# A change to a kernel

A Trainium2 kernel in raw Bass. Each change is traced through the code before it is run; then its result is given, and at the end why.

## The inputs

From the reference program:

~~~python
D_MODEL = 1024
BATCH = 1
SEQ = 4096
DEPTH = 1
DEC_BATCH = 8
DEC_SEQ = 16
PAST_LEN = 1024
CHUNK = 64
SSD_WIDTH = D_MODEL // 2
SSD_HEAD_DIM = 64
SSD_HEADS = SSD_WIDTH // SSD_HEAD_DIM
SSD_GROUPS = 2
SSD_HEADS_PER_GROUP = SSD_HEADS // SSD_GROUPS
SSD_STATE = 128
CONV_WIDTH = 4
CONV_DIM = SSD_WIDTH + 2 * SSD_GROUPS * SSD_STATE
GMLP_WIDTH = D_MODEL - SSD_WIDTH
GMLP_GROUPS = 8
GMLP_GROUP_DIM = GMLP_WIDTH // GMLP_GROUPS
GMLP_CHUNK = 128
IN_PROJ = SSD_WIDTH + CONV_DIM + SSD_HEADS + 2 * GMLP_WIDTH
N_EXPERT_GROUPS = 4
EXPERTS_PER_GROUP = 8
N_EXPERTS = N_EXPERT_GROUPS * EXPERTS_PER_GROUP
TOP_K_IN_GROUP = 2
D_EXPERT = 256
MOE_BLOCK = 128
EPS = 1e-6
kernel_name = "hybrid_ssd_gmlp_hmoe_stream_step"
~~~

The reference program's inputs, by name, type and shape:

~~~text
x_prompt: float32 [1, 4096, 1024]
x_sample: float32 [8, 16, 1024]
cache_conv: float32 [1, 8, 3, 1024]
state_ssm: float32 [1, 8, 8, 64, 128]
norm1_g: float32 [1, 1024]
w_in: float32 [1, 1024, 2568]
conv_w: float32 [1, 4, 1024]
conv_b: float32 [1, 1024]
dt_bias: float32 [1, 8]
a_log: float32 [1, 8]
d_skip: float32 [1, 8]
ssm_norm_g: float32 [1, 512]
ln_v_g: float32 [1, 512]
ln_v_b: float32 [1, 512]
w_spatial: float32 [1, 8, 128, 128]
b_spatial: float32 [1, 8, 128]
w_out: float32 [1, 1024, 1024]
norm2_g: float32 [1, 1024]
w_router_group: float32 [1, 1024, 4]
b_router_group: float32 [1, 4]
w_router_expert: float32 [1, 1024, 32]
b_router_expert: float32 [1, 32]
w_gate: float32 [1, 32, 1024, 256]
w_up: float32 [1, 32, 1024, 256]
w_down: float32 [1, 32, 256, 1024]
final_norm_g: float32 [1024]
~~~

## The kernel

This version passes the check below. Parts that the changes do not touch are left out, as marked.

~~~python
from contextlib import ExitStack
import concourse.bass as bass
from concourse import mybir
F32 = mybir.dt.float32
I32 = mybir.dt.int32
U32 = mybir.dt.uint32
ALU = mybir.AluOpType
ACT = mybir.ActivationFunctionType
AX = mybir.AxisListType
P = 128
D = 1024
KD = D // P
SEQ = 4096
NP = SEQ // P
NT = NP + 1
T = NT * P
SB, SL = 8, 16
H, HD = 8, 64
G, N = 2, 128
W = H * HD
CD = W + 2 * G * N
CB = CD // P
CW = 4
INP = W + CD + H + 2 * W
COL_Z, COL_X, COL_DT, COL_GU, COL_GV = 0, W, W + CD, W + CD + H, W + CD + H + W
# ... lines 26 to 31 left out
R_SG = R_BSP + H
R_BSS = R_SG + W // P
NROW = R_BSS + H
# ... lines 35 to 52 left out
        self.before, self.per_turn = self.base + self.n, per_turn
# ... lines 54 to 58 left out
def after(eng, sem, n):
    if isinstance(n, int) and n <= 0:
        return
    eng.wait_ge(sem, n)
DVE_TURN, POOL_TURN = 102, 32
def build(nc, x_prompt, x_sample, cache_conv, state_ssm, norm1_g, w_in, conv_w, conv_b, dt_bias, a_log,
# ... lines 65 to 68 left out
    with ctx:
# ... lines 70 to 80 left out
        arena = sb("arena", [P, ARENA])
# ... lines 82 to 84 left out
        tri = sb("tri", [P, P])
        stri = sb("stri", [P, P])
        tri_s = sb("tri_s", [P, P])
# ... lines 88 to 97 left out
        small_b = sb("small_b", [P, 3 * H])
        dtb_b, alog_b, dsk_b = (small_b[:, k * H:(k + 1) * H] for k in range(3))
        aneg_b = sb("aneg_b", [P, H])
        rb_b = sb("rb_b", [P, NR])
        wr_sb = sb("wr_sb", [P, KD, NR])
        wsT = sb("wsT", [P, H, P])
# ... lines 104 to 115 left out
        zz = [sb("zz", [P, W])] * 2
        gv = sb("gv", [P, W])
        dec = sb("dec", [P, H, P])
# ... lines 119 to 126 left out
        h2 = sb("h2", [P, D])
        rows = h2[0:NROW, 0:P]
        iota_i = ycat[:, 0:NR + 1 + NBLK].bitcast(I32)
        dt_t = sb("dt_t", [P, H])
        adt = sb("adt", [P, H])
        dtw = sb("dtw", [P, 8, H])
        e_in = sb("e_in", [P, 3 * H])
        e_out = sb("e_out", [P, 3 * H])
# ... lines 135 to 149 left out
        picks = sb("picks", [P, NT, 6])
        pend_i = sb("pend_i", [P, NE], I32)
        tab = sb("tab", [P, 3, NBLK], I32)
        rowpos = sb("rowpos", [P, NT, 2], I32)
# ... lines 154 to 157 left out
        PB = [ps(f"PB{u}", [P, 512]) for u in range(2)]
# ... lines 159 to 161 left out
        MB = ps("MB", [P, 512])
        dt_p, acs_p, tot_p = MB[:, 0:H], MB[:, H:2 * H], MB[:, 2 * H:3 * H]
# ... lines 164 to 166 left out
        names = """started consts w_scaled eout_a cols_full cols_out ws_full ws_out states_zero
            xsq_ready xr_ready x_scaled xT_full xT_out
            proj0 proj1 proj_gv proj_gu proj_z xbc0_out xbc1_out gv_out gu_out z_out
            xbcT_full xbcT_out halo_saved conv_done zs_ready xc_ready cb_done xb_full xb_out
            dt_done dt_read lg_read cb_read rank_read dtneg_ready dtexp_ready dtrec_ready dt_ready trid_ready acs_done bcast_done
            ein_ready eout_ready seg_done decay_ready dec_ready xw_ready
            mixed_done bn_ready vr_ready v_ready ycat_hi
            ydiag_done yoff_done states_done state_ready gated_ready ysq_ready yr_ready ycat_ready
            ycT_full ycT_out out0 out1 x2_half x2_ready x2sq_ready x2r_ready h2_ready
            h2T_full h2T_out logits_done gexin_ready gexout_ready pick_ready rank_done slots_ready
            smp_zero smp_cache_T smp_cache_out smp_ws_T smp_ws_out smp_st_T smp_st_out smp_masks smp_dec_full
            smp_dec_out smp_new stateT_full stateT_out
# ... lines 179 to 188 left out
        smp_cache_loaded, smp_st_loaded, smp_ws_loaded = sem("smp_cache_loaded"), sem("smp_st_loaded"), sem("smp_ws_loaded")
# ... lines 190 to 203 left out
        def at_tile(tiles, t):
            if isinstance(t, int):
                return tiles[t, :, :]
            return tiles[bass.ds(t, 1), :, :].rearrange("a p d -> (a p) d")
        def input_tile(t):
            if isinstance(t, int) and t == NP:
# ... lines 210 to 221 left out
        wsT_s = take(H * P).rearrange("p (h t) -> p h t", h=H)
        ws_nat = take(H * P).rearrange("p (h t) -> p h t", h=H)
# ... lines 224 to 234 left out
        pickk = take(2 * NT).rearrange("p (t a) -> p t a", a=2)
        pos_t = take(2 * NT * NE).rearrange("p (t e) -> p t e", e=NE)
# ... lines 237 to 245 left out
        class Turn:
            def __init__(self, j, u):
                self.j, self.u = j, u
                self.i = 2 * j + u
                n = self.i if isinstance(self.i, int) else None
                self.first, self.sample, self.end = n == 0, n == NP, n == NT
                self.prev = not self.first
                self.next, self.next2, self.next3 = (n is None or n + k <= NP for k in (1, 2, 3))
        def over_tiles(eng, turn, steps=None, per_turn=0):
            turn(Turn(0, 0))
            turn(Turn(0, 1))
            last = NP // 2 - 2
# ... lines 258 to 266 left out
            for i in range(2 * last, NT + 1):
                turn(Turn(i // 2, i % 2))
        def transpose8(pe, src, waits, done):
            for b in range(2):
                for sm, n in waits(b):
                    after(pe, s[sm], n)
                for k in range(4):
                    mm = nc.tensor.transpose(TB[b][:, k, :], src(4 * b + k), ident[:])
                mm.then_inc(s[done], 1)
        def block_of(t):
            return lambda c: t[:, c * P:(c + 1) * P]
        def project(pe, u, out, col, n, done, waits):
            for sm, v in waits:
                pe.wait_ge(s[sm], v)
            for k in range(KD):
                mm = nc.tensor.matmul(out, hT[u][:, k, :], w_in_sb[:, k, col:col + n], start=k == 0, stop=k == KD - 1)
            mm.then_inc(s[done], 1)
        def pe_turn(pe, tn):
# ... lines 285 to 289 left out
            if tn.sample:
                pe_sample_setup(pe)
            before = (lambda b: [("xT_out", 3 + b)]) if tn.first else \
                (lambda b: [("smp_st_out", SB - 1 + b)]) if tn.sample else (lambda b: [("ycT_out", 2 * i - 1 + b)])
            transpose8(pe, block_of(xbc), lambda b: [(f"xbc{b}_out", i + 1)] + before(b), "xbcT_full")
            cum, tot = (tri_s, blk_s) if tn.sample else (tri, ones)
            pe.wait_ge(s["dt_ready"], i + 1)
            pe.wait_ge(s["dt_read"], i + 1)
            nc.tensor.matmul(acs_p, cum[:], adt[:], start=True, stop=True)
            nc.tensor.matmul(tot_p, tot[:], adt[:], start=True, stop=True).then_inc(s["acs_done"], 1)
            pe.wait_ge(s["trid_ready"], i + 1)
            pe.wait_ge(s["state_ready"], i + 1)
            if tn.sample:
                pe.wait_ge(s["smp_cache_out"], 2)
            for b in range(2):
                mm = nc.tensor.matmul(SS[:, b, :], tot[:], flat(dec[:, half(b), :]), start=True, stop=True)
            mm.then_inc(s["bcast_done"], 1)
            if tn.next:
# ... lines 308 to 317 stand in the diff
            for b in range(2):
                pe.wait_ge(*((s["xbcT_out"], 1 + b) if tn.first else (s["h2T_out"], 2 * i - 1 + b)))
                for k in range(4 - 2 * b):
                    mm = nc.tensor.transpose(TB[b][:, k, :], xc[:, 4 * b + k, :], ident[:])
                mm.then_inc(s["xb_full"], 1)
            if tn.next:
# ... lines 324 to 330 stand in the diff
                pe.wait_ge(s["ws_out"], 2)
            ws = wsT_s if tn.sample else wsT
            for h in range(H):
                c = slice(h * HD, (h + 1) * HD)
                mm = nc.tensor.matmul(PB[0][:, c], ws[:, h, :], gv[:, c], start=True, stop=True)
# ... lines 336 to 338 left out
            after(pe, s["gated_ready"], i)
            for h in range(H):
                c = slice(h * HD, (h + 1) * HD)
                mm = nc.tensor.matmul(YB[:, c], dec[:, h, :], xdt[:, c], start=True, stop=True)
            mm.then_inc(s["ydiag_done"], 1)
            if tn.sample:
                pe_sample_states(pe)
            else:
                for g in range(G):
                    c = slice(g * 256, (g + 1) * 256)
                    mm = nc.tensor.matmul(SS[:, 0, c], xc[:, 6 + g, :], state[:, c], start=True, stop=True)
                mm.then_inc(s["yoff_done"], 1)
                for g in range(G):
                    c = slice(g * 256, (g + 1) * 256)
                    mm = nc.tensor.matmul(SS[:, 1, c], btok[:, g * N:(g + 1) * N], xw[:, c], start=True, stop=True)
# ... lines 354 to 369 stand in the diff
            for b in range(2):
                if tn.next:
                    pe.wait_ge(s[("gu_out", "z_out")[b]], i + 2)
                else:
                    pe.wait_ge(*((s["ycat_hi"], i + 1) if b == 0 else (s["x2_half"], 2 * i)))
                for k in range(KD):
# ... lines 376 to 392 stand in the diff
            pe.wait_ge(smp_cache_loaded, 16)
            pe.wait_ge(s["state_ready"], NP + 1)
            R = SB * (CW - 1)
            for c in range(CB):
                mm = nc.tensor.transpose(SS[:, c // 4, (c % 4) * R:(c % 4 + 1) * R], cache_sb[0:R, c * P:(c + 1) * P],
# ... lines 398 to 400 left out
            transpose8(pe, lambda c: ws_nat[:, c, :], lambda b: [("ycT_out", 2 * NP - 1 + b)], "smp_ws_T")
# ... lines 402 to 407 left out
        def pe_sample_states(pe):
            pe.wait_ge(s["smp_masks"], 3)
            pe.wait_ge(s["smp_st_out"], SB)
            pe.wait_ge(s["seg_done"], NP + 1)
            for g in range(G):
                for q in range(SB):
# ... lines 414 to 420 stand in the diff
            for n in range(8):
                after(pe, s["smp_new"], n)
# ... lines 423 to 429 stand in the diff
                if k == 0:
                    mm.then_inc(s["dn_full"], 1)
            mm.then_inc(s["stateT_full"], 1)
        def pe_phase1(pe):
            pe.wait_ge(s["consts"], 1)
            pe.wait_ge(s["x_scaled"], 1)
            transpose8(pe, block_of(x_in[0]), lambda b: [], "xT_full")
# ... lines 437 to 444 left out
            transpose8(pe, block_of(x_in[1]), lambda b: [("xT_out", 1 + b)], "xT_full")
            pe.wait_ge(s["w_scaled"], 1)
            project(pe, 0, PB[0][:, :], COL_X, 512, "proj0", [("xT_out", 2)])
            project(pe, 0, PB[1][:, :], COL_X + 512, 512, "proj1", [])
            project(pe, 0, PB[0][:, :], COL_GU, 512, "proj_gu", [("xbc0_out", 1)])
            project(pe, 0, PB[1][:, :], COL_GV, 512, "proj_gv", [("xbc1_out", 1)])
            project(pe, 0, dt_p, COL_DT, H, "dt_done", [("cols_out", 1)])
            project(pe, 0, PB[1][:, :], COL_Z, 512, "proj_z", [("gv_out", 1)])
            pe.wait_ge(s["ws_out"], 2)
            over_tiles(pe, lambda tn: pe_turn(pe, tn))
        def act_turn(act, tn):
# ... lines 456 to 460 left out
            if tn.sample:
                act_sample_setup(act)
            for b in range(2):
                act.wait_ge(s["xbcT_full"], 2 * i + 1 + b)
                if tn.sample:
                    for k in range(4):
                        ins = nc.scalar.activation(xT_s[:, 4 * b + k, :, CW - 1:],
                                                   TB[b][:, k, :].rearrange("p (q l) -> p q l", q=SB), ACT.Copy)
                else:
                    act.wait_ge(s["halo_saved"], i + 1)
                    ins = nc.scalar.activation(xT[:, half(b), CW - 1:], TB[b][:, :, :], ACT.Copy)
                ins.then_inc(s["xbcT_out"], 1)
            act.wait_ge(s["z_out"], i + 1)
            nc.scalar.activation(zz[u][:, :], zz[u][:, :], ACT.Silu).then_inc(s["zs_ready"], 1)
            if tn.next:
                act.wait_ge(s["proj0"], i + 2)
                if isinstance(i, int) and i == NP - 1:
                    act.wait_ge(convp_stored, 16)
                nc.scalar.activation(xbc[:, 0:512], PB[0][:, :], ACT.Copy).then_inc(s["xbc0_out"], 1)
            act.wait_ge(s["conv_done"], i + 1)
            nc.scalar.activation(xc[:, :, :], xc[:, :, :], ACT.Silu).then_inc(s["xc_ready"], 1)
            act.wait_ge(s["ein_ready"], i + 1)
# ... lines 483 to 485 left out
            nc.scalar.activation(dec[:, :, :], dec[:, :, :], ACT.Exp).then_inc(s["decay_ready"], 1)
            if tn.prev:
                act_h2T(act, i)
            act.wait_ge(s["xb_full"], 2 * i + 1)
            after(act, s["gated_ready"], i)
            nc.scalar.activation(xtok[:, :], flat(TB[0][:, :, :]), ACT.Copy).then_inc(s["xb_out"], 1)
            act.wait_ge(s["xb_full"], 2 * i + 2)
            after(act, s["states_done"], i)
            nc.scalar.activation(btok[:, :], flat(TB[1][:, 0:2, :]), ACT.Copy).then_inc(s["xb_out"], 1)
            if tn.next:
                act.wait_ge(s["proj1"], i + 2)
                nc.scalar.activation(xbc[:, 512:], PB[1][:, :], ACT.Copy).then_inc(s["xbc1_out"], 1)
            if tn.prev:
# ... lines 499 to 502 left out
            if tn.sample:
                act.wait_ge(s["smp_dec_full"], 1)
                nc.scalar.activation(st_dec, sd_p, ACT.Exp).then_inc(s["smp_dec_out"], 1)
            act.wait_ge(s["gated_ready"], i + 1)
            for g in range(G):
                c = slice(g * 256, (g + 1) * 256)
                ins = nc.scalar.activation(tmp[:, c], yb[:, c], ACT.Square, accum_out=sq[:, 2 + g:3 + g])
            ins.then_inc(s["ysq_ready"], 1)
            if tn.next:
                act.wait_ge(s["proj_gv"], i + 2)
                act.wait_ge(s["mixed_done"], i + 1)
# ... lines 514 to 521 stand in the diff
                act.wait_ge(s["dtneg_ready"], i + 2)
                nc.scalar.activation(dtw[:, 2, :], dtw[:, 1, :], ACT.Exp).then_inc(s["dtexp_ready"], 1)
            for b in range(2):
# ... lines 525 to 530 stand in the diff
            nc.scalar.activation(h2[:, :], x_res[u][:, :], ACT.Square, accum_out=sq[:, 1:2]).then_inc(s["x2sq_ready"], 1)
        def act_xsq(act, j, u):
            act.wait_ge(x_loaded[u], 16 * (j + 1))
            nc.scalar.activation(flat(hT[u][:, :, :]), x_in[u][:, :], ACT.Square, accum_out=sq[:, 0:1]).then_inc(s["xsq_ready"], 1)
        def act_xT(act, t, u):
            for b in range(2):
                act.wait_ge(s["xT_full"], 2 * t + 1 + b)
                nc.scalar.activation(hT[u][:, half(b), :], TB[b][:, :, :], ACT.Copy).then_inc(s["xT_out"], 1)
        def act_h2T(act, i):
            for b in range(2):
                act.wait_ge(s["h2T_full"], 2 * i - 1 + b)
                nc.scalar.activation(tT[:, half(b), :], TB[b][:, :, :], ACT.Copy).then_inc(s["h2T_out"], 1)
        def act_sample_setup(act):
            R = SB * (CW - 1)
            act.wait_ge(s["smp_cache_T"], 1)
            for b in range(2):
                for k in range(4):
                    ins = nc.scalar.activation(xT_s[:, 4 * b + k, :, 0:CW - 1],
                                               SS[:, b, k * R:(k + 1) * R].rearrange("p (q l) -> p q l", q=SB), ACT.Copy)
                ins.then_inc(s["smp_cache_out"], 1)
            for q in range(SB):
                act.wait_ge(s["smp_st_T"], q + 1)
                nc.scalar.activation(st_T[:, q, :], flat(TB[q % 2][:, :, :]), ACT.Copy).then_inc(s["smp_st_out"], 1)
        def act_end(act):
            act_h2T(act, NT)
            act.wait_ge(s["gexin_ready"], NT)
            nc.scalar.activation(gexo[:, :], gex[:, :], ACT.Exp).then_inc(s["gexout_ready"], 1)
            act.wait_ge(s["stateT_full"], 1)
            nc.scalar.activation(tmp[:, :], YB[:, :], ACT.Copy).then_inc(s["stateT_out"], 1)
        def act_phase1(act):
# ... lines 561 to 568 left out
            nc.scalar.activation(xbc[:, 0:512], PB[0][:, :], ACT.Copy).then_inc(s["xbc0_out"], 1)
            act.wait_ge(s["proj1"], 1)
            nc.scalar.activation(xbc[:, 512:], PB[1][:, :], ACT.Copy).then_inc(s["xbc1_out"], 1)
            act.wait_ge(s["proj_gu"], 1)
            nc.scalar.activation(gu[0][:, :], PB[0][:, :], ACT.Gelu_apprx_tanh).then_inc(s["gu_out"], 1)
            act.wait_ge(s["proj_gv"], 1)
            nc.scalar.activation(gv[:, :], PB[1][:, :], ACT.Gelu_apprx_tanh).then_inc(s["gv_out"], 1)
            act.wait_ge(s["dtneg_ready"], 1)
            nc.scalar.activation(dtw[:, 2, :], dtw[:, 1, :], ACT.Exp).then_inc(s["dtexp_ready"], 1)
            act.wait_ge(s["proj_z"], 1)
            nc.scalar.activation(zz[0][:, :], PB[1][:, :], ACT.Copy).then_inc(s["z_out"], 1)
            over_tiles(act, lambda tn: act_turn(act, tn))
        V = nc.vector
        def per_head(ap):
            return ap.rearrange("p (h a) -> p h a", a=1).broadcast_to([P, H, HD])
        def heads(ap):
            return ap.rearrange("p (h d) -> p h d", h=H)
        def dve_turn(dve, st, tn):
            i, j, u = tn.i, tn.j, tn.u
            v = 1 - u
            if tn.end:
                dve_route(dve, st, NT)
                dve_slots(dve, st, NT)
                return
            if tn.sample:
                for b in range(2):
                    dve.wait_ge(s["smp_ws_T"], b + 1)
                    V.tensor_tensor(wsT_s[:, half(b), :], TB[b][:, :, :], over(tri_s, 4), ALU.mult).then_inc(s["smp_ws_out"], 1)
            dve.wait_ge(s["xbcT_out"], 2 * (i + 1))
            tap = cols[:, R_CW:R_CW + CW * CB].rearrange("p (w b) -> p w b", w=CW)
            for w in range(CW - 1, -1, -1):
                for c in range(CB):
                    if tn.sample:
# ... lines 602 to 612 left out
            V.tensor_copy(xT[:, :, 0:CW - 1], xT[:, :, P:]).then_inc(s["halo_saved"], 1)
            dve.wait_ge(s["acs_done"], i + 1)
            st.link(V.tensor_copy(e_in[:, 0:2 * H], MB[:, H:3 * H]))
            V.tensor_tensor(e_in[:, 2 * H:], e_in[:, H:2 * H], e_in[:, 0:H], ALU.subtract).then_inc(s["ein_ready"], 1)
            dve.wait_ge(s["bcast_done"], i + 1)
            for h in range(H):
# ... lines 619 to 626 stand in the diff
            dve.wait_ge(s["cb_read"], i + 1)
            dve.wait_ge(s["decay_ready"], i + 1)
            for g in range(G):
                ins = V.tensor_tensor(dec[:, half(g), :], dec[:, half(g), :],
                                      cbm[:, g:g + 1, :].broadcast_to([P, 4, P]), ALU.mult)
            ins.then_inc(s["dec_ready"], 1)
            dve.wait_ge(s["xb_out"], 2 * (i + 1))
            dve.wait_ge(s["eout_ready"], i + 1)
            st.link(V.tensor_tensor(heads(xdt[:, :]), heads(xtok[:, :]), per_head(dt_t[:, :]), ALU.mult))
            V.tensor_tensor(heads(xw[:, :]), heads(xdt[:, :]), per_head(e_out[:, 2 * H:]), ALU.mult).then_inc(s["xw_ready"], 1)
            st.inc(V.tensor_tensor(heads(yb[:, :]), heads(xtok[:, :]), per_head(dsk_b), ALU.mult))
# ... lines 638 to 644 stand in the diff
            b0 = R_BSS if tn.sample else R_BSP
            st.link(V.tensor_tensor(heads(tmp[:, :]), heads(PB[0][:, :]), per_head(cols[:, b0:b0 + H]), ALU.add))
            V.tensor_tensor(ycat[:, W:], tmp[:, :], gu[u][:, :], ALU.mult).then_inc(s["ycat_hi"], 1)
            dve.wait_ge(s["ydiag_done"], i + 1)
            dve.wait_ge(s["ycat_hi"], i + 1)
            st.inc(V.tensor_tensor(yb[:, :], yb[:, :], YB[:, :], ALU.add))
            dve.wait_ge(s["yoff_done"], i + 1)
            st.link(V.tensor_tensor(heads(tmp[:, :]), heads(SS[:, 0, :]), per_head(e_out[:, 0:H]), ALU.mult))
            st.link(V.tensor_tensor(yb[:, :], yb[:, :], tmp[:, :], ALU.add))
            dve.wait_ge(s["zs_ready"], i + 1)
            V.tensor_tensor(yb[:, :], yb[:, :], zz[u][:, :], ALU.mult).then_inc(s["gated_ready"], 1)
            if tn.sample:
                dve_sample_states(dve, st)
            else:
# ... lines 659 to 672 stand in the diff
                dve.wait_ge(s[f"out{b}"], i + 1)
                V.tensor_tensor(x_res[u][:, c], x_res[u][:, c], PB[b][:, :], ALU.add).then_inc(s["x2_half"], 1)
            dve.wait_ge(s["x2_half"], 2 * (i + 1))
            dve.wait_ge(s["x2r_ready"], i + 1)
            V.scalar_tensor_tensor(out=h2[:, :], in0=x_res[u][:, :], scalar=rs[:, 1:2], in1=g2_b[:, :],
                                   op0=ALU.mult, op1=ALU.mult).then_inc(s["h2_ready"], 1)
        def over(mask, n):
            return mask[:, :].rearrange("p (a t) -> p a t", a=1).broadcast_to([P, n, P])
# ... lines 681 to 683 left out
        def dve_v(dve, st, t):
            dve.wait_ge(s["gv_out"], t + 1)
            st.inc(V.bn_stats(bn6[:, :], gv[:, :]))
            st.wait()
            if not isinstance(t, int):
# ... lines 689 to 694 left out
        def dve_dt(dve, st, t):
            dve.wait_ge(s["dt_done"], t + 1)
            V.tensor_tensor(dtw[:, 0, :], dt_p, dtb_b, ALU.add).then_inc(s["dt_read"], 1)
            dve.wait_ge(s["dt_read"], t + 1)
            V.scalar_tensor_tensor(out=dtw[:, 1, :], in0=dtw[:, 0, :], scalar=-1.0, in1=dtw[:, 0, :],
                                   op0=ALU.mult, op1=ALU.min).then_inc(s["dtneg_ready"], 1)
            dve.wait_ge(s["dtexp_ready"], t + 1)
            st.link(V.tensor_scalar(dtw[:, 3, :], dtw[:, 2, :], 2.0, None, ALU.add))
            V.reciprocal(dtw[:, 4, :], dtw[:, 3, :]).then_inc(s["dtrec_ready"], 1)
# ... lines 704 to 709 left out
        def dve_route(dve, st, i):
            dve.wait_ge(s["logits_done"], i)
            V.tensor_tensor(lgs[:, :], lg_p, rb_b[:, :], ALU.add).then_inc(s["lg_read"], 1)
            dve.wait_ge(s["lg_read"], i)
            gbest, gkey, b1, k1, b2, k2 = (rt[:, c:c + 1] for c in range(6))
            gone = rt[:, 12:16]
            first_max(st, lgs[:, 0:NG], NG, iota_g[:, :], gbest, gkey, eqt[:, 0:NG], gone)
            st.inc(V.tensor_scalar(gex[:, 0:NG], lgs[:, 0:NG], gbest, None, ALU.subtract))
            st.link(V.tensor_scalar(gone, gone, -1.0, BIG, ALU.add, ALU.mult))
            st.link(V.tensor_tensor(em[:, :].rearrange("p (g e) -> p g e", g=NG), lgs[:, NG:].rearrange("p (g e) -> p g e", g=NG),
                                    gone.rearrange("p (g a) -> p g a", a=1).broadcast_to([P, NG, EG]), ALU.add))
            first_max(st, em[:, :], NE, iota_e[:, :], b1, k1, eqt[:, :], oh[:, 0, :])
            st.link(V.scalar_tensor_tensor(out=em[:, :], in0=oh[:, 0, :], scalar=-4.0 * BIG, in1=em[:, :], op0=ALU.mult, op1=ALU.add))
            first_max(st, em[:, :], NE, iota_e[:, :], b2, k2, eqt[:, :], oh[:, 1, :])
            V.tensor_tensor(gex[:, NG:], b2, b1, ALU.subtract).then_inc(s["gexin_ready"], 1)
            V.tensor_tensor(oh[:, 2, :], oh[:, 0, :], oh[:, 1, :], ALU.add).then_inc(s["pick_ready"], 1)
        def dve_slots(dve, st, i):
            k1, k2 = rt[:, 3:4], rt[:, 5:6]
            ssum, den, w1, w2, p1, p2 = (rt[:, c:c + 1] for c in range(6, 12))
            dve.wait_ge(s["gexout_ready"], i)
            st.link(V.tensor_reduce(ssum, gexo[:, 0:NG], AX.X, ALU.add))
            st.link(V.tensor_scalar(den, gexo[:, NG:], 1.0, ssum, ALU.add, ALU.mult))
            st.link(V.reciprocal(w1, den))
            st.inc(V.tensor_tensor(w2, w1, gexo[:, NG:], ALU.mult))
            dve.wait_ge(s["rank_done"], i)
            st.link(V.tensor_tensor(rk[:, :], rk_p, carry[:, :], ALU.add))
            V.tensor_tensor(carry[:, :], carry[:, :], cnt_p, ALU.add).then_inc(s["rank_read"], 1)
            for k, p in ((0, p1), (1, p2)):
                st.link(V.tensor_tensor(eqt[:, :], oh[:, k, :], rk[:, :], ALU.mult))
                st.link(V.tensor_reduce(p, eqt[:, :], AX.X, ALU.add))
            sl = rt[:, 0:3]
            st.inc(V.scalar_tensor_tensor(out=rt[:, 0:1], in0=k1, scalar=float(T), in1=p1, op0=ALU.mult, op1=ALU.add))
            st.link(V.scalar_tensor_tensor(out=rt[:, 1:2], in0=k2, scalar=float(T), in1=p2, op0=ALU.mult, op1=ALU.add))
            after(dve, scattered, 32 * (i - 1))
            st.inc(V.tensor_scalar(slots[:, 0:2], rt[:, 0:2], float(NE * T), None, ALU.add))
            st.inc(V.tensor_copy(slots[:, 2:3], tok_id[:, :]))
            pk = picks[:, bass.ds(i - 1, 1), :].rearrange("p a c -> p (a c)") if not isinstance(i, int) else picks[:, i - 1, :]
            st.inc(V.tensor_copy(pk[:, 0:1], k1))
            st.inc(V.tensor_copy(pk[:, 1:2], k2))
            st.inc(V.tensor_copy(pk[:, 2:4], rt[:, 10:12]))
            st.inc(V.tensor_copy(pk[:, 4:6], rt[:, 8:10]))
            st.wait()
            V.tensor_scalar(tok_id[:, :], tok_id[:, :], float(P), None, ALU.add).then_inc(s["slots_ready"], 1)
            dve.wait_ge(s["slots_ready"], i)
        def dve_sample_masks(dve, st):
            dve.wait_ge(s["smp_zero"], 2)
            dve.wait_ge(s["xc_ready"], NT)
# ... lines 757 to 760 left out
            for g in range(G):
                ins = V.tensor_tensor(bmask[:, g, :, :],
                                      btok[:, g * N:(g + 1) * N].rearrange("p (a n) -> p a n", a=1).broadcast_to([P, SB, N]),
                                      row_s[:, :].rearrange("p (q a) -> p q a", a=1).broadcast_to([P, SB, N]), ALU.mult)
            ins.then_inc(s["smp_masks"], 1)
            V.tensor_copy(heads(adt_e), per_head(adt[:, :])).then_inc(s["smp_masks"], 1)
        def dve_sample_states(dve, st):
            dve.wait_ge(s["smp_dec_out"], 1)
            for n in range(8):
                b, w = n // 2, n % 2
                o = st_old[:, half(w), b, :]
                d = st_dec[:, b * SB + 4 * w:b * SB + 4 * w + 4].rearrange("p (q a) -> p q a", a=1).broadcast_to([P, 4, N])
                dve.wait_ge(s["states_done"], NP + 1 + n)
                st.link(V.tensor_tensor(o, o, d, ALU.mult))
                V.tensor_tensor(o, o, SS[:, 1, :].rearrange("p (q n) -> p q n", q=4), ALU.add).then_inc(s["smp_new"], 1)
        def dve_phase1(dve):
# ... lines 777 to 787 left out
            for b in range(2):
                V.tensor_tensor(wsT[:, half(b), :], SS[:, b, :].rearrange("p (h t) -> p h t", h=4), over(tri, 4),
# ... lines 790 to 792 left out
                if k % 4 == 0:
                    dve.wait_ge(win_loaded[k // 4], 16)
                ins = V.tensor_scalar(w_in_sb[:, k, :], w_in_sb[:, k, :], cols[:, R_G1 + k:R_G1 + k + 1], None, ALU.mult)
            ins.then_inc(s["w_scaled"], 1)
            dve.wait_ge(wout_loaded, 16)
# ... lines 798 to 805 stand in the diff
            if not isinstance(n, int):
                nc.gpsimd.tensor_tensor(spare[:, k:k + 1], neg_half[:, 0:1], neg_half[:, 0:1], ALU.mult)
        def root(pool, st, out, in_, scale, n):
            st.link(nc.gpsimd.tensor_scalar(out, in_, scale, EPS, ALU.mult, ALU.add))
            return nc.gpsimd.tensor_tensor(out, out, neg_half[:, 0:n], ALU.pow)
        def pool_turn(pool, st, tn):
            i, j, u = tn.i, tn.j, tn.u
# ... lines 813 to 828 stand in the diff
                root(pool, st, rs[:, 0:1], sq[:, 0:1], 1.0 / D, 1).then_inc(s["xr_ready"], 1)
# ... lines 830 to 847 stand in the diff
            r, r2, a = dtw[:, 5, :], dtw[:, 6, :], dtw[:, 7, :]
            st.link(g.tensor_tensor(r, dtw[:, 2, :], dtw[:, 4, :], ALU.mult))
            st.link(g.tensor_tensor(r2, r, r, ALU.mult))
            st.link(g.tensor_scalar(a, r2, ARTANH[4], ARTANH[3], ALU.mult, ALU.add))
            for k in (2, 1, 0):
                st.link(g.tensor_tensor(a, a, r2, ALU.mult))
                st.link(g.tensor_scalar(a, a, ARTANH[k], None, ALU.add))
            st.inc(g.tensor_scalar(dtw[:, 3, :], dtw[:, 0, :], 0.0, None, ALU.max))
# ... lines 856 to 861 stand in the diff
            if isinstance(i, int) and i == 1:
                pool.wait_ge(slots_zeroed, 16 * 8)
            for k in range(2):
                nc.gpsimd.indirect_dma_start(out=slot_d[:, :], out_offset=bass.IndirectOffsetOnAxis(ap=slots[:, k:k + 1], axis=0),
                                             in_=slots[:, 2:3], in_offset=None).then_inc(scattered, 16)
        def pool_phase1(pool):
# ... lines 868 to 878 left out
            select(tri[:], ones[:], ALU.is_ge, 0.0, 0, [[1, P]], -1)
# ... lines 880 to 885 left out
            st.link(g.tensor_tensor(tri_s[:], tri[:], blk_s[:], ALU.mult))
# ... lines 887 to 891 left out
            st.inc(g.tensor_copy(iota_e[:], iota_i[:, NG:NR]))
            st.inc(g.tensor_copy(iota_b[:], iota_i[:, NR + 1:]))
            g.tensor_copy(tok_id[:], iota_i[:, NR:NR + 1]).then_inc(s["consts"], 1)
            for t in range(2):
                pool.wait_ge(s["xsq_ready"], t + 1)
# ... lines 897 to 903 stand in the diff
            i, j, u = tn.i, tn.j, tn.u
            v = 1 - u
            if tn.next3:
                sp.wait_ge(s["xT_full"], 2 * (i + 2))
                sp.dma_start(x_in[v][:, :], input_tile(i + 3)).then_inc(x_loaded[v], 16)
            if tn.prev:
                sp.wait_ge(s["h2_ready"], i)
                sp.dma_start(at_tile(x2_tiles, i - 1), x_res[v][:, :]).then_inc(x2_stored, 16)
                sp.dma_start(at_tile(h2_tiles, i - 1), h2[:, :]).then_inc(h2_stored, 16)
            if tn.next:
                after(sp, x2_stored, 16 * i)
                sp.dma_start(x_res[v][:, :], input_tile(i + 1)).then_inc(res_loaded[v], 16)
# ... lines 916 to 922 stand in the diff
                for q in range(SB):
                    c = slice(q * SL, (q + 1) * SL)
                    sp.dma_start(ws_nat[c, :, c], w_spatial[0, :, 0:SL, 0:SL].rearrange("h t s -> t h s")).then_inc(smp_ws_loaded, 16)
            if tn.sample:
                sp.wait_ge(s["xbc1_out"], NT)
                for k in range(CW - 1):
                    sp.dma_start(conv_sample[0, :, k, :], xbc[SL - CW + 1 + k::SL, :]).then_inc(convs_stored, 16)
                sp.wait_ge(s["v_ready"], NT)
# ... lines 931 to 937 left out
        def sp_phase1(sp):
# ... lines 939 to 951 left out
            for k, w in enumerate((dt_bias, a_log, d_skip)):
                row(small_b[:, k * H:(k + 1) * H], w.broadcast_to([P, H]))
            row(rb_b[:, 0:NG], b_rg.broadcast_to([P, NG]))
            row(rb_b[:, NG:], b_re.broadcast_to([P, NE]))
            row(g2_b[:, :], norm2_g.broadcast_to([P, D]))
            row(lng_b[:, :], ln_v_g.broadcast_to([P, W]))
            row(lnb_b[:, :], ln_v_b.broadcast_to([P, W]))
# ... lines 959 to 986 left out
        def dve_tables(dve, st):
# ... lines 988 to 995 left out
            def over_b(x):
                return x.rearrange("p (a e) -> p a e", a=1).broadcast_to(shape)
            def over_e(x):
                return x.rearrange("p (b a) -> p b a", a=1).broadcast_to(shape)
# ... lines 1000 to 1014 left out
            shape2 = [P, 2 * NT, NE]
            def over_t(x):
                return x.rearrange("p (a e) -> p a e", a=1).broadcast_to(shape2)
            pk = flat(pickk[:, :, :])
            st.link(V.tensor_copy(pickk[:, :, :], picks[:, :, 0:2]))
            st.link(V.tensor_tensor(pos_t, over_t(iota_e[:, :]), pk.rearrange("p (t a) -> p t a", a=1).broadcast_to(shape2), ALU.is_equal))
# ... lines 1021 to 1024 left out
        def sp_phase2(sp):
            def load(e, slot):
# ... lines 1027 to 1029 left out
                def of(x):
                    return x[0, e, :, :] if isinstance(e, int) else x[0, bass.ds(e, 1), :, :].rearrange("a k n -> (a k) n")
# ... lines 1032 to 1047 left out
        def pool_phase2(pool):
            pool.wait_ge(scattered, 32 * NT)
            pool.wait_ge(h2_stored, 16 * NT)
# ... lines 1051 to 1054 left out
            def turn(j, u, last):
# ... lines 1056 to 1059 left out
                after(pool, s["gx_T"], 2 * (b - 1))
                after(pool, s["fenced"], b)
# ... lines 1062 to 1067 left out
        def pe_rows(pe, u, j):
            b = 2 * j + u
            pe.wait_ge(gathered[u], 16 * (j + 1))
            for k in range(2):
                after(pe, s[f"gx_out{k}"], b)
# ... lines 1073 to 1076 left out
        def pe_gate_up(pe, u, j):
# ... lines 1078 to 1083 left out
            after(pe, s["hb_ready"], b - 1)
            for k in range(KD):
                mm = nc.tensor.matmul(PB[u][:, :], hT[u][:, k, :], arena[:, bass.ds(slot + k * 2 * DE, 2 * DE)],
                                      start=k == 0, stop=k == KD - 1)
            mm.then_inc(s["gu_full"], 1)
        def pe_phase2(pe):
            pe.wait_ge(s["tables"], 1)
            pe.wait_ge(s["stateT_out"], 1)
            pe.wait_ge(s["h2T_out"], 2 * NT)
            pe.wait_ge(s["h2_ready"], NT)
            pe.wait_ge(s["smp_new"], 8)
            def turn(j, u, last):
# ... lines 1096 to 1101 left out
                after(pe, s["hbT_out"], b)
# ... lines 1103 to 1107 left out
                for n in range(2):
                    after(pe, s[f"dn_out{n}"], b)
# ... lines 1110 to 1117 left out
        def act_phase2(act):
            act.wait_ge(x2_stored, 16 * NT)
            def rows0(b, u):
                act.wait_ge(s["gx_T"], 2 * b + 1)
                after(act, s["gu_full"], b - 1)
                nc.scalar.activation(hT[u][:, half(0), :], TB[0][:, :, :], ACT.Copy).then_inc(s["gx_out0"], 1)
            def turn(j, u, last):
# ... lines 1125 to 1128 left out
                after(act, s["hb_ready"], b - 1)
                nc.scalar.activation(silu_g[u], PB[u][:, 0:DE], ACT.Silu).then_inc(s["silu_out"], 1)
                act.wait_ge(s["hbT_full"], b + 1)
                after(act, s["dn_full"], b + 1)
                nc.scalar.activation(hTb, YBv, ACT.Copy).then_inc(s["hbT_out"], 1)
                act.wait_ge(s["dn_full"], b + 2)
                after(act, ys_stored[u], 16 * j)
                nc.scalar.activation(x_res[u][:, 0:512], SS[:, 0, :], ACT.Copy).then_inc(s["dn_out0"], 1)
# ... lines 1137 to 1141 left out
        def dve_phase2(dve):
            def rows1(b, u):
                dve.wait_ge(s["gx_T"], 2 * b + 2)
                after(dve, s["gu_full"], b - 1)
                V.tensor_copy(hT[u][:, half(1), :], TB[1][:, :, :]).then_inc(s["gx_out1"], 1)
            def turn(j, u, last):
# ... lines 1148 to 1151 left out
                after(dve, s["hbT_full"], b - 1)
                V.tensor_tensor(hb2[u], silu_g[u], PB[u][:, DE:], ALU.mult).then_inc(s["hb_ready"], 1)
                dve.wait_ge(s["dn_full"], b + 2)
                after(dve, ys_stored[u], 16 * j)
                V.tensor_copy(x_res[u][:, 512:], SS[:, 1, :]).then_inc(s["dn_out1"], 1)
            dve.wait_ge(x2_stored, 16 * NT)
            rows1(0, 0)
            over_blocks(dve, turn)
        def over_out(eng, turn):
            turn(0, 0)
            turn(0, 1)
            with eng.Fori(1, NP // 2) as j:
                turn(j, 0)
                turn(j, 1)
            turn(NP // 2, 0)
        def sp_phase3(sp):
            sp.wait_ge(s["dn_full"], NBLK + 1)
            sp.dma_start(gf_b, final_norm_g.rearrange("(a n) -> a n", a=1).broadcast_to([P, D])).then_inc(gf_loaded, 16)
# ... lines 1170 to 1172 left out
            def turn(j, u):
                t = 2 * j + u
                sp.wait_ge(s["fin_out"], t + 1)
                known = isinstance(t, int)
                out = y_sample.rearrange("b l d -> (b l) d") if known and t == NP else at_tile(y_tiles, t)
                sp.dma_start(out, fin_o[u]).then_inc(fy_stored[u], 16)
                if not known or t + 2 <= NP:
# ... lines 1180 to 1182 left out
            with sp.Fori(1, NP // 2 - 1) as j:
                turn(j, 0)
                turn(j, 1)
            for t in range(NP - 2, NT):
                turn(t // 2, t % 2)
            for u in range(2):
                sp.wait_ge(fy_stored[u], 16 * (NP // 2 + 1 - u))
            for sm, n in ((convp_stored, 1), (convs_stored, CW - 1), (vs_stored, 1), (ssm_stored, 2), (x2_stored, NT), (h2_stored, NT)):
                sp.wait_ge(sm, 16 * n)
        def pool_phase3(pool, st):
            for u in range(2):
                pool.wait_ge(ys_stored[u], 16 * (NBLK // 2))
            def turn(j, u):
                t = 2 * j + u
                pool.wait_ge(s["fin_idx"], t + 1)
                after(pool, s["fin_out"], t - 1)
# ... lines 1199 to 1202 left out
                if isinstance(t, int) and t == 0:
# ... lines 1204 to 1212 left out
            pool_r(NP)
# ... lines 1214 to 1220 left out
        def dve_phase3(dve):
            def turn(j, u):
                t = 2 * j + u
                known = isinstance(t, int)
                dve.wait_ge(fx_loaded[u], 16 * (j + 1))
                dve.wait_ge(fy_gathered[u], 32 * (j + 1))
                if not known or t + 2 <= NP:
# ... lines 1228 to 1230 left out
                after(dve, s["fin_out"], t)
# ... lines 1232 to 1239 left out
                after(dve, fy_stored[u], 16 * j)
# ... lines 1241 to 1247 left out
            with dve.Fori(1, NP // 2 - 1) as j:
                turn(j, 0)
                turn(j, 1)
            for t in range(NP - 2, NT):
# ... lines 1252 to 1282 left out
_OUTS = [(1, SEQ, D), (SB, SL, D), (1, 1, CW - 1, CD), (1, 1, H, HD, N), (1, SB, CW - 1, CD), (1, SB, H, HD, N),
# ... lines 1284 to 1299 left out
~~~

## The check

Each version is built for the chip and then run in the instruction-level simulator with its race detector on. The run must end, and the outputs must be finite and agree with the reference within bounds. A version can fail by a data race, a semaphore race, a deadlock, NaN or inf, wrong values, a read of memory that it has not written, or a refusal by the build. The simulator fills memory that was never written with NaN and refuses most reads of bytes that still belong to an earlier tile.

## Change 1, to the kernel above

~~~diff
--- before.py
+++ after.py
@@ -308,10 +308,11 @@
                 project(pe, v, PB[0][:, :], COL_X, 512, "proj0",
                         [("xT_out", 2 * (i + 2)), ("gu_out", 1) if tn.first else ("x2_half", 2 * i - 1)])
             if tn.prev:
-                pe_router(pe, i, lambda b: [("xbcT_out", 2 * i + 1 + b)])
+                pe.wait_ge(s["h2_ready"], i)
+                transpose8(pe, block_of(h2), lambda b: [("xbcT_out", 2 * i + 1 + b)], "h2T_full")
             pe.wait_ge(s["xc_ready"], i + 1)
             after(pe, s["dec_ready"], i)
-            pe.wait_ge(*((s["ein_ready"], 1) if tn.first else (s["lg_read"], i)))
+            pe.wait_ge(s["ein_ready"], i + 1)
             for g in range(G):
                 mm = nc.tensor.matmul(cb_p[:, g * P:(g + 1) * P], xc[:, 4 + g, :], xc[:, 6 + g, :], start=True, stop=True)
             mm.then_inc(s["cb_done"], 1)
@@ -324,7 +325,7 @@
                 project(pe, v, PB[1][:, :], COL_X + 512, 512, "proj1",
                         [("z_out", 1) if tn.first else ("x2_half", 2 * i)])
             if tn.prev:
-                pe_rank(pe, i)
+                pe_router(pe, i)
             pe.wait_ge(s["v_ready"], i + 1)
             pe.wait_ge(*((s["xbc0_out"], i + 2) if tn.next else (s["x2_half"], 2 * i - 1)))
             if tn.first:
@@ -354,16 +355,19 @@
                 mm.then_inc(s["states_done"], 1)
             if tn.next:
                 project(pe, v, PB[1][:, :], COL_GV, 512, "proj_gv", [("xbc1_out", i + 2)])
+            if tn.prev:
+                pe_rank(pe, i, tn.sample)
+            if tn.next:
                 project(pe, v, PB[0][:, :], COL_GU, 512, "proj_gu", [("ycat_hi", i + 1)])
-                project(pe, v, PB[1][:, :], COL_Z, 512, "proj_z", [("gv_out", i + 2)])
+                project(pe, v, dt_p, COL_DT, H, "dt_done", [("cb_read", 1) if tn.first else ("rank_read", i)])
             if tn.next2:
                 pe.wait_ge(s["x_scaled"], i + 3)
                 transpose8(pe, block_of(x_in[u]), lambda b: [("xb_out", 2 * i + 1 + b)], "xT_full")
-            if tn.next:
-                project(pe, v, dt_p, COL_DT, H, "dt_done", [("cb_read", 1) if tn.first else ("rank_read", i)])
             pe.wait_ge(s["ycat_ready"], i + 1)
             transpose8(pe, block_of(ycat),
                        lambda b: [("xT_out", 2 * i + 5 + b) if tn.next2 else ("xb_out", 2 * i + 1 + b)], "ycT_full")
+            if tn.next:
+                project(pe, v, PB[1][:, :], COL_Z, 512, "proj_z", [("gv_out", i + 2)])
             pe.wait_ge(s["ycT_out"], 2 * (i + 1))
             if tn.first:
                 pe.wait_ge(s["w_scaled"], 2)
@@ -376,17 +380,16 @@
                     mm = nc.tensor.matmul(PB[b][:, :], tT[:, k, :], w_out_sb[:, k, b * 512:(b + 1) * 512],
                                           start=k == 0, stop=k == KD - 1)
                 mm.then_inc(s[f"out{b}"], 1)
-        def pe_router(pe, i, banks, banked=True):
-            pe.wait_ge(s["h2_ready"], i)
-            transpose8(pe, block_of(h2), banks, "h2T_full")
+        def pe_router(pe, i):
             pe.wait_ge(s["h2T_out"], 2 * i)
-            pe.wait_ge(*((s["ein_ready"], i + 1) if banked else (s["smp_dec_out"], 1)))
+            pe.wait_ge(*((s["rank_read"], NP) if isinstance(i, int) and i == NT else (s["cb_read"], i + 1)))
             for k in range(KD):
                 mm = nc.tensor.matmul(lg_p, tT[:, k, :], wr_sb[:, k, :], start=k == 0, stop=k == KD - 1)
             mm.then_inc(s["logits_done"], 1)
-        def pe_rank(pe, i):
+        def pe_rank(pe, i, after_decay=False):
             pe.wait_ge(s["pick_ready"], i)
-            pe.wait_ge(s["cb_read"], min(i + 1, NT) if isinstance(i, int) else i + 1)
+            if after_decay:
+                pe.wait_ge(s["smp_dec_out"], 1)
             nc.tensor.matmul(rk_p, stri[:], oh[:, 2, :], start=True, stop=True)
             nc.tensor.matmul(cnt_p, ones[:], oh[:, 2, :], start=True, stop=True).then_inc(s["rank_done"], 1)
         def pe_sample_setup(pe):
@@ -414,7 +417,7 @@
                     mm = nc.tensor.matmul(SS[:, 0, g * 256:(g + 1) * 256], cmask[:, g, q * P:(q + 1) * P],
                                           st_T[:, q, g * 256:(g + 1) * 256], start=q == 0, stop=q == SB - 1)
             mm.then_inc(s["yoff_done"], 1)
-            pe.wait_ge(s["rank_read"], NP)
+            pe.wait_ge(s["lg_read"], NP)
             for b in range(4):
                 mm = nc.tensor.matmul(sd_p[:, b * SB:(b + 1) * SB], adt_e[:, b * P:(b + 1) * P], row_s[:], start=True, stop=True)
             mm.then_inc(s["smp_dec_full"], 1)
@@ -423,7 +426,9 @@
                 nc.tensor.matmul(SS[:, 1, :], xw[:, (n // 2) * P:(n // 2 + 1) * P],
                                  flat(bmask[:, n // 4, half(n % 2), :]), start=True, stop=True).then_inc(s["states_done"], 1)
         def pe_end(pe, tn):
-            pe_router(pe, NT, lambda b: [("ycT_out", 2 * NT - 1 + b)], False)
+            pe.wait_ge(s["h2_ready"], NT)
+            transpose8(pe, block_of(h2), lambda b: [("ycT_out", 2 * NT - 1 + b)], "h2T_full")
+            pe_router(pe, NT)
             pe_rank(pe, NT)
             for k in range(4):
                 mm = nc.tensor.transpose(YB[:, k * P:(k + 1) * P], state[:, k * P:(k + 1) * P], ident[:])
@@ -514,8 +519,6 @@
                 nc.scalar.activation(gv[:, :], PB[1][:, :], ACT.Gelu_apprx_tanh).then_inc(s["gv_out"], 1)
                 act.wait_ge(s["proj_gu"], i + 2)
                 nc.scalar.activation(gu[v][:, :], PB[0][:, :], ACT.Gelu_apprx_tanh).then_inc(s["gu_out"], 1)
-                act.wait_ge(s["proj_z"], i + 2)
-                nc.scalar.activation(zz[v][:, :], PB[1][:, :], ACT.Copy).then_inc(s["z_out"], 1)
             if tn.next2:
                 act_xT(act, i + 2, u)
             if tn.next:
@@ -525,6 +528,9 @@
                 act.wait_ge(s["ycT_full"], 2 * i + 1 + b)
                 after(act, s["logits_done"], i)
                 nc.scalar.activation(tT[:, half(b), :], TB[b][:, :, :], ACT.Copy).then_inc(s["ycT_out"], 1)
+            if tn.next:
+                act.wait_ge(s["proj_z"], i + 2)
+                nc.scalar.activation(zz[v][:, :], PB[1][:, :], ACT.Copy).then_inc(s["z_out"], 1)
             act.wait_ge(s["x2_half"], 2 * (i + 1))
             after(act, h2_stored, 16 * i)
             after(act, s["h2T_full"], 2 * i)
@@ -619,8 +625,6 @@
                 a = e_in[:, h:h + 1]
                 ins = V.tensor_scalar(dec[:, h, :], SS[:, h // 4, (h % 4) * P:(h % 4 + 1) * P], a, a, ALU.min, ALU.subtract)
             ins.then_inc(s["seg_done"], 1)
-            if tn.prev:
-                dve_route(dve, st, i)
             dve.wait_ge(s["cb_done"], i + 1)
             V.tensor_tensor(cbm[:, :, :], cb_p.rearrange("p (g t) -> p g t", g=G),
                             over(tri_s if tn.sample else tri, G), ALU.mult).then_inc(s["cb_read"], 1)
@@ -638,7 +642,7 @@
             if tn.sample:
                 dve_sample_masks(dve, st)
             if tn.prev:
-                dve_slots(dve, st, i)
+                dve_route(dve, st, i)
             if tn.next2:
                 dve_scale_x(dve, i + 2, u)
             dve.wait_ge(s["mixed_done"], i + 1)
@@ -659,14 +663,16 @@
                 dve.wait_ge(s["states_done"], i + 1)
                 st.link(V.tensor_tensor(heads(state[:, :]), heads(state[:, :]), per_head(e_out[:, H:2 * H]), ALU.mult))
                 V.tensor_tensor(state[:, :], state[:, :], SS[:, 1, :], ALU.add).then_inc(s["state_ready"], 1)
+            if tn.prev:
+                dve_slots(dve, st, i)
             dve.wait_ge(s["yr_ready"], i + 1)
             for g in range(G):
                 c = slice(g * 256, (g + 1) * 256)
                 ins = V.tensor_scalar(ycat[:, c], yb[:, c], rs[:, 2 + g:3 + g], None, ALU.mult)
             ins.then_inc(s["ycat_ready"], 1)
             if tn.next:
+                dve_dt(dve, st, i + 1)
                 dve_v(dve, st, i + 1)
-                dve_dt(dve, st, i + 1)
             dve.wait_ge(res_loaded[u], 16 * (j + 1))
             for b in range(2):
                 c = slice(b * 512, (b + 1) * 512)
@@ -798,8 +804,8 @@
             for k in range(W // P):
                 ins = V.tensor_scalar(w_out_sb[:, k, :], w_out_sb[:, k, :], cols[:, R_SG + k:R_SG + k + 1], None, ALU.mult)
             ins.then_inc(s["w_scaled"], 1)
+            dve_dt(dve, st, 0)
             dve_v(dve, st, 0)
-            dve_dt(dve, st, 0)
             over_tiles(dve, lambda tn: dve_turn(dve, st, tn), st, DVE_TURN)
             return st
         def fence(n, k):
@@ -813,16 +819,9 @@
             if tn.end:
                 pool_scatter(pool, NT)
                 return
-            after(pool, s["ydiag_done"], i)
-            pool.wait_ge(s["dt_ready"], i + 1)
-            nc.gpsimd.tensor_tensor(dec[:, :, :], over(tri_s if tn.sample else tri, H),
-                                    adt[:, :].rearrange("p (h a) -> p h a", a=1).broadcast_to([P, H, P]),
-                                    ALU.mult).then_inc(s["trid_ready"], 1)
             if tn.sample:
-                pool.wait_ge(s["dt_done"], NT)
+                pool.wait_ge(s["proj_z"], NT)
                 nc.gpsimd.memset(cmask[:, :, :], 0.0).then_inc(s["smp_zero"], 1)
-            if tn.prev:
-                pool_scatter(pool, i)
             if tn.next2:
                 pool.wait_ge(s["xsq_ready"], i + 3)
                 fence(i, 1)
@@ -830,18 +829,22 @@
             pool.wait_ge(s["ysq_ready"], i + 1)
             fence(i, 1)
             root(pool, st, rs[:, 2:4], sq[:, 2:4], 1.0 / 256, 2).then_inc(s["yr_ready"], 1)
+            if tn.prev:
+                pool_scatter(pool, i)
             if tn.next:
-                pool_v_dt(pool, st, i + 1)
+                pool_dt(pool, st, i + 1)
+                pool_v(pool, st, i + 1)
             if isinstance(i, int) and i == NP - 1:
-                pool.wait_ge(s["dt_done"], NT)
+                pool.wait_ge(s["proj_z"], NT)
                 nc.gpsimd.memset(ws_nat[:, :, :], 0.0).then_inc(s["smp_zero"], 1)
             pool.wait_ge(s["x2sq_ready"], i + 1)
             fence(i, 1)
             root(pool, st, rs[:, 1:2], sq[:, 1:2], 1.0 / D, 1).then_inc(s["x2r_ready"], 1)
-        def pool_v_dt(pool, st, t):
+        def pool_v(pool, st, t):
             pool.wait_ge(s["bn_ready"], t + 1)
             fence(t, 1)
             root(pool, st, rs[:, 4:5], mv[:, 1:2], 1.0, 1).then_inc(s["vr_ready"], 1)
+        def pool_dt(pool, st, t):
             g = nc.gpsimd
             pool.wait_ge(s["dtrec_ready"], t + 1)
             after(pool, s["xw_ready"], t)
@@ -856,6 +859,11 @@
             st.link(g.tensor_tensor(a, a, r, ALU.mult))
             st.link(g.tensor_tensor(dt_t[:, :], a, dtw[:, 3, :], ALU.add))
             g.tensor_tensor(adt[:, :], dt_t[:, :], aneg_b[:, :], ALU.mult).then_inc(s["dt_ready"], 1)
+            pool.wait_ge(s["dt_ready"], t + 1)
+            after(pool, s["ydiag_done"], t)
+            mask = tri_s if isinstance(t, int) and t == NP else tri
+            g.tensor_tensor(dec[:, :, :], over(mask, H), adt[:, :].rearrange("p (h a) -> p h a", a=1).broadcast_to([P, H, P]),
+                            ALU.mult).then_inc(s["trid_ready"], 1)
         def pool_scatter(pool, i):
             pool.wait_ge(s["slots_ready"], i)
             fence(i, 2)
@@ -897,7 +905,8 @@
                 if t == 1:
                     pool.wait_ge(s["x_scaled"], 1)
                 root(pool, st, rs[:, 0:1], sq[:, 0:1], 1.0 / D, 1).then_inc(s["xr_ready"], 1)
-            pool_v_dt(pool, st, 0)
+            pool_dt(pool, st, 0)
+            pool_v(pool, st, 0)
             over_tiles(pool, lambda tn: pool_turn(pool, st, tn), st, POOL_TURN)
             return st
         def sp_turn(sp, tn):
@@ -916,7 +925,7 @@
             if isinstance(i, int) and i == NP - 1:
                 sp.wait_ge(s["xbc1_out"], NP)
                 sp.dma_start(conv_prompt[0, 0, :, :], xbc[P - CW + 1:, :]).then_inc(convp_stored, 16)
-                sp.wait_ge(s["dt_done"], NT)
+                sp.wait_ge(s["proj_z"], NT)
                 sp.dma_start(cache_sb[0:SB * (CW - 1), :], cache_conv.rearrange("a q l c -> (a q l) c")).then_inc(smp_cache_loaded, 16)
                 sp.dma_start(st_old, state_ssm.rearrange("a q (b h) d n -> (h d) (a q) b n", b=4)).then_inc(smp_st_loaded, 16)
                 sp.wait_ge(s["smp_zero"], 1)
~~~

### Trace

1. Hunks in order.
   - PE turn: h2 transposes (TB banks) stay before `cb_done`. The router matmul (`lg_p`) moves after `proj1`. The cb wait becomes `ein_ready` i+1.
   - PE turn: `pe_rank` moves after `proj_gv`, `dt_p` goes ahead of the `x_in` transposes, and `proj_z` (PB[1], hT[v]) goes after the `ycat` transposes.
   - `pe_router`/`pe_rank`: waits become `cb_read` i+1, `rank_read` NP at the end, and `smp_dec_out` for the sample rank.
   - Sample states: the `sd_p` guard becomes `lg_read` NP. `pe_end` spells out its h2 transposes.
   - ACT: the `zz` copy (`z_out`) moves behind `ycT_out`.
   - DVE: `dve_route` moves to where `dve_slots` stood, slots go after the state update, and `dve_dt` goes before `dve_v` (phase 1 too).
   - Pool: `dec` = mask*adt (`trid_ready`) moves into `pool_dt`; the scatter goes after `yr_ready`; `pool_v_dt` is split, dt first.
   - Pool and SP: the waits on `dt_done` NT become `proj_z` NT.

2. MB holds `dt_p, acs_p, tot_p`. The lines placing `cb_p, lg_p, rk_p, cnt_p, sd_p` are left out, so the safe assumption is that all share one bank. PE writes in turn i, each with its guard:
   - acs/tot: `dt_read` i+1.
   - cb: `ein_ready` i+1. The e_in copy that reads MB is `st.link`ed before the subtract that increments it.
   - router: `cb_read` i+1.
   - rank: `pick_ready` i. It is incremented after DVE's `lg_read` wait.
   - dt for i+1: `rank_read` i, or `cb_read` 1 in turn 0. `rk_p` is read by a linked op before the `cnt_p` read that increments `rank_read`.

   The next acs waits for `dt_read` i+2. Each PE write thus follows the last MB read, as the bank-collision rule in the Trainium skill's PSUM page requires. No start flag falls inside an open accumulation group in MB: router and dt groups are each issued without another MB matmul between.

3. Sample turn, i=32: the router waits `cb_read` 33. `sd_p` waits `lg_read` 32, ACT reads `sd_p` and increments `smp_dec_out`, and rank waits for that. The end router waits `rank_read` 32, which follows rank and so follows ACT's read. With `i == NT` the test selects that wait; otherwise `cb_read` 34 would never come, since only 33 increments occur. Inside the dynamic loop `isinstance(i, int)` is false and `cb_read` i+1 is used. This closes.

4. Does the new DVE place for route form a cycle? DVE in turn i reaches route after `xw_ready`. `logits_done` i needs `h2T_out` 2i (ACT, after `decay_ready`), `cb_read` i+1 (DVE, earlier) and `proj1`, whose PB[1] wait `x2_half` 2i is from the previous turn. PE's xb transposes need `h2T_out`, and ACT supplies it before waiting on `xb_full`. So route proceeds, then `x_scaled`, then `mixed_done`, which PE issues right after the router. No cycle.

5. Slots: `gexout_ready` i comes from ACT; the probable lines 499 to 502 are left out, but they sit before ACT's `gated_ready` wait, and `gexin_ready` precedes DVE's gated work. `rank_done` i needs `pick_ready` i and `proj_gv`, whose `xbc1_out` ACT gives before. In the sample turn PE reaches rank after eight state matmuls; those need `smp_new`, which DVE gives before slots. Then `rank_read` i releases dt on PE, while `proj_gu` needs only `ycat_hi`, already given.

6. Rest of a middle turn, i=10. PE: dt (`dt_done` 12), `x_in` transposes (`xT_full` up to 26), then the `ycat_ready` 11 wait. DVE needs `yr_ready` 11 for that; Pool gives it before its scatter wait on `slots_ready` 10, so no cycle there. ACT: `gv_out`, `gu_out`, act_xT, `dtneg_ready` 12, `dtexp_ready`, then `ycT_full`. DVE's dt follows `ycat_ready`, and PE has issued dt already. PE's ycT transposes wait `xT_out` 25 and 26, given by ACT before `dtneg`. `proj_z` needs `gv_out` 12; ACT copies z after `ycT_out`; `out1` waits `z_out` 12. All advance.

7. DVE then waits in `dve_v` for `vr_ready`, and Pool reaches `pool_v` after scatter and `pool_dt`. `pool_dt(11)` needs `dtrec_ready` 12 (DVE gave it just before), `xw_ready` 11 and `ydiag_done` 11. All are past. Phase 1: DVE dt first needs ACT's `dtexp`, after `gv_out` and before the z copy; PE's `proj_z` needs only `gv_out`. `ydiag_done` 0 is skipped by `after`. Pool's order agrees.

8. Early overwrite of `adt` and `dec` by Pool for tile t while tile t-1 is live? `adt` is read by acs/tot and by Pool's own mask product; `xw_ready` t lies after `acs_done` and, through `bcast_done`, after `trid_ready`. `dt_t` is read by the linked `xdt` op before `xw_ready`. `dec` is last read by ydiag: `after(pool, s["ydiag_done"], t)`. Turn i's bcast, seg, exp and cb product on `dec` all precede ydiag. The new read of `adt` has `pool.wait_ge(s["dt_ready"], t + 1)`, so the GPSIMD same-engine hazard closes. `trid_ready` totals 1 + 32 = 33, as PE expects. The sample mask is chosen at t == NP with i = 31, a peeled integer turn. Operands are SBUF only.

9. `hT[v]` is now last read by `proj_z`. Its next overwrites are act_xT or act_xsq in turn i+1, on ACT, which waited `proj_z` i+2 itself. `zz` is one buffer (`* 2`): the copy for i+1 follows ACT's `gated_ready` i+1 wait, and gating is DVE's last read. PB[1]: gv evacuated, z, then out1 after `z_out`. PB[0] is unchanged.

10. `tT`: the router reads it later, and ACT's ycT copy has `after(act, s["logits_done"], i)`. The h2 copy follows `h2_ready`, hence after the out matmuls.

11. Routing state across the longer gap: `oh`, `gex` and the `k1`, `k2` columns of `rt` of tile i are not rewritten before slots(i) reaches its `st.wait`. `carry` written with `rank_read` is reread a turn later, after DVE's `dt_done` wait, which PE reached through `rank_read` i; at the end, through `logits_done` 33. The allocations of these small buffers are left out.

12. Loop step counts: `DVE_TURN, POOL_TURN` are unchanged. Moves preserve the number of `st` steps and the new Pool product uses no `st`. `yb` set by `st.inc` before masks is covered by the later `st.link` waits before `yb += YB`.

13. The arena reuse guard: the last `w_in_sb` reader is now `proj_z` NT (33 = 1 + 32), and Pool's two memsets and SP's loads wait for it. At i=31 Pool waits after `yr_ready` and after `pool_v`; `proj_z` needs nothing later from Pool or SP. SP has issued the `x_res` load already. Further uses of the arena in sample setup follow those loads or `smp_zero`.

14. Nothing found. The riskiest new access is Pool's early `dec` write for the next tile, closed by `ydiag_done` t; next is the MB reuse chain, closed by `rank_read`/`cb_read`/`ein_ready`. The remaining risk is in left-out aliases. The forecast is a pass.

Verdict before the run: it passes the check (chance of passing: 88 in 100).

### Result

The version passed the check.

## Why change 1 passed

A near version failed with a data race:

~~~text
RaceCondition: Single-core race (core 0)
READ(arena) without proper synchronization with prior op WRITE(arena) that updates smp_cache_loaded to 16, but this READ only waited on smp_cache_loaded >= 0. The prior op is SDMA packets on HWDGE queue of SP (qSPDynamicHW) engines 0,1,2,3,4,5,6,7,8,9,10,11 (#164 on engine 0).
Prior Instruction I-6673 :  SP DMACopy wait:S[dt_done]>=33 out=[dt.float32@arena_set+15808:[[20544, 24], [1, 1024]]] in=[dt.float32@in_cache_conv_set:[[1024, 24], [1, 1024]]] queue=qSPDynamicHW mode=Copy oob_is_err=True cce_op=AluOpType.bypass single_packet=False ant_dge_precooked=True  update:S[smp_cache_loaded]+=16
[cut]
~~~

From that version to this one:

~~~diff
--- before.py
+++ after.py
@@ -821,5 +821,5 @@
                 return
             if tn.sample:
-                pool.wait_ge(s["dt_done"], NT)
+                pool.wait_ge(s["proj_z"], NT)
                 nc.gpsimd.memset(cmask[:, :, :], 0.0).then_inc(s["smp_zero"], 1)
             if tn.next2:
@@ -836,5 +836,5 @@
                 pool_v(pool, st, i + 1)
             if isinstance(i, int) and i == NP - 1:
-                pool.wait_ge(s["dt_done"], NT)
+                pool.wait_ge(s["proj_z"], NT)
                 nc.gpsimd.memset(ws_nat[:, :, :], 0.0).then_inc(s["smp_zero"], 1)
             pool.wait_ge(s["x2sq_ready"], i + 1)
@@ -926,5 +926,5 @@
                 sp.wait_ge(s["xbc1_out"], NP)
                 sp.dma_start(conv_prompt[0, 0, :, :], xbc[P - CW + 1:, :]).then_inc(convp_stored, 16)
-                sp.wait_ge(s["dt_done"], NT)
+                sp.wait_ge(s["proj_z"], NT)
                 sp.dma_start(cache_sb[0:SB * (CW - 1), :], cache_conv.rearrange("a q l c -> (a q l) c")).then_inc(smp_cache_loaded, 16)
                 sp.dma_start(st_old, state_ssm.rearrange("a q (b h) d n -> (h d) (a q) b n", b=4)).then_inc(smp_st_loaded, 16)
~~~

The easiest place to break was the reuse of the `arena`, whose `w_in_sb` weights are replaced from i = NP - 1 on by the sample tile's data. Change 1 puts the `dt_p` projection early and makes `project(pe, v, PB[1][:, :], COL_Z, 512, "proj_z", ...)` the last projection of the turn. `dt_done` reaching NT then no longer shows that PE has finished reading `w_in_sb`: the COL_Z matmuls come after it.

The near version kept `wait_ge(s["dt_done"], NT)`. Its message shows the SP load of `in_cache_conv` into the arena, `wait:S[dt_done]>=33`, and a READ of the arena that waited on `smp_cache_loaded >= 0`, that is, not on the load at all. The reader is not named; likely it is the COL_Z projection reading `w_in_sb`.

In this version SP's loads and Pool's two `memset` calls wait for `s["proj_z"], NT`. `proj_z` counts 1 in phase 1 and 32 in the turns, so 33 is the very last `w_in_sb` read. The rule, from the code and the message, is that a region reused by another engine needs a wait that covers its last reader, directly or through other waits. Before the change the `dt_p` projection stood after `proj_z`, so `dt_done` was that last reader.

On a chip. No chip run of this version is shown, and a pass in the simulator leaves that open.

The trace in hindsight. The forecast was right. Step 13 decided it: it named `proj_z` NT as the last `w_in_sb` reader, counted 33 = 1 + 32, and matched it to Pool's memsets and SP's loads. Step 14 ranked the `dec` write as riskiest instead; the near version shows the arena wait was the one that mattered.

No step was found that makes the forecast wrong, but step 8's list of the readers of `adt` is incomplete: in the sample turn `dve_sample_masks` also reads it, in `V.tensor_copy(heads(adt_e), per_head(adt[:, :]))`. That is harmless, because no `pool_dt` overwrites `adt` after tile NP.

Steps 2, 5, 11 and 12 lean on left-out lines: the placement of `cb_p`, `lg_p`, `rk_p`, `cnt_p` and `sd_p`, ACT's lines before `gated_ready`, the small buffers' allocations and the `st` counter. The pass settles these doubts for the simulator's run only.

To carry over. When a change reorders the projections on PE, find the new last reader of the weights and check that every wait guarding reuse of their arena covers that reader, directly or through other waits, and not only the former last one.
